# A change to a kernel

A Trainium2 kernel in raw Bass. Each change is traced through the code before it is run; then its result is given, and at the end why.

## The inputs

From the reference program:

~~~python
D_MODEL = 2048
BATCH = 1
SEQ = 256
DEPTH = 2
N_MIXERS = 2
N_S5 = (DEPTH + 1) // 2
N_DSA = DEPTH // 2
S5_GROUP = 16
S5_GROUPS = D_MODEL // S5_GROUP
S5_STATE = 64
DT_MIN = 0.001
DT_MAX = 0.1
N_HEADS = 16
HEAD_DIM = D_MODEL // N_HEADS
IDX_HEADS = 16
IDX_DIM = 64
TOPK_MAX = 256
Q_BLOCK = 128
ROPE_THETA = 10000.0
DSA_IN = 3 * D_MODEL + IDX_HEADS * IDX_DIM + IDX_HEADS + IDX_DIM
D_FF = ((8 * D_MODEL // 3 + 255) // 256) * 256
ALPHA = (2.0 * DEPTH) ** 0.25
BETA = (8.0 * DEPTH) ** -0.25
LN_EPS = 1e-5
kernel_name = "hybrid_s5_dsa_deepnorm_adaln"
_drawn_inputs = setup_inputs
def setup_inputs(seed: int = 0) -> dict:
    key = jax.random.key(seed)
    ks = jax.random.split(key, 24)
    f32 = jnp.float32
    D = D_MODEL
    def nrm(k, shape, scale):
        return jax.random.normal(k, shape, f32) * scale
    x = nrm(ks[0], (BATCH, SEQ, D), 1.0)
    c = nrm(ks[1], (BATCH, D), 1.0)
    positions = (jax.random.randint(ks[2], (BATCH, 1), 0, 4096) + jnp.arange(SEQ)[None, :]).astype(jnp.int32)
    ada_w = nrm(ks[3], (DEPTH, D, 6 * D), 0.1 * D ** -0.5)
    ada_b = nrm(ks[4], (DEPTH, 6 * D), 0.01)
    ln_g = 1.0 + nrm(ks[5], (DEPTH, 2, D), 0.02)
    ln_b = nrm(ks[6], (DEPTH, 2, D), 0.02)
    s5_in_w = nrm(ks[7], (N_S5, D, D), D ** -0.5)
    n_idx = jnp.arange(S5_STATE, dtype=f32)
    s5_a_re = -0.5 * jnp.exp(nrm(ks[8], (N_S5, S5_GROUPS, S5_STATE), 0.05))
    s5_a_im = math.pi * n_idx + nrm(ks[9], (N_S5, S5_GROUPS, S5_STATE), 0.05)
    s5_log_dt = jax.random.uniform(ks[10], (N_S5, S5_GROUPS), f32, math.log(DT_MIN), math.log(DT_MAX))
    s5_b_re = nrm(ks[11], (N_S5, S5_GROUPS, S5_STATE, S5_GROUP), (2 * S5_GROUP) ** -0.5)
    s5_b_im = nrm(ks[12], (N_S5, S5_GROUPS, S5_STATE, S5_GROUP), (2 * S5_GROUP) ** -0.5)
    s5_c_re = nrm(ks[13], (N_S5, S5_GROUPS, S5_GROUP, S5_STATE), S5_STATE ** -0.5)
    s5_c_im = nrm(ks[14], (N_S5, S5_GROUPS, S5_GROUP, S5_STATE), S5_STATE ** -0.5)
    s5_d = nrm(ks[15], (N_S5, D), 1.0)
    s5_glu_w = nrm(ks[16], (N_S5, D, 2 * D), D ** -0.5)
    s5_glu_w = s5_glu_w.at[:, :, :D].multiply(BETA)
    s5_glu_b = nrm(ks[17], (N_S5, 2 * D), 0.01)
    dsa_in_w = nrm(ks[18], (N_DSA, D, DSA_IN), D ** -0.5)
    dsa_out_w = nrm(ks[19], (N_DSA, D, D), BETA * D ** -0.5)
    ffn_w_in = nrm(ks[20], (DEPTH, D, 2 * D_FF), D ** -0.5)
    ffn_w_out = nrm(ks[21], (DEPTH, D_FF, D), BETA * D_FF ** -0.5)
    return {"x": x, "c": c, "positions": positions, "ada_w": ada_w, "ada_b": ada_b,
            "ln_g": ln_g, "ln_b": ln_b, "s5_in_w": s5_in_w, "s5_a_re": s5_a_re, "s5_a_im": s5_a_im,
            "s5_log_dt": s5_log_dt, "s5_b_re": s5_b_re, "s5_b_im": s5_b_im, "s5_c_re": s5_c_re,
            "s5_c_im": s5_c_im, "s5_d": s5_d, "s5_glu_w": s5_glu_w, "s5_glu_b": s5_glu_b,
            "dsa_in_w": dsa_in_w, "dsa_out_w": dsa_out_w, "ffn_w_in": ffn_w_in, "ffn_w_out": ffn_w_out}
def setup_inputs(seed=0):
    import zlib
    import numpy as np
    out = dict(_drawn_inputs(seed))
    spreads = {}
    factors = {'ada_b': 4.95,
     's5_a_re': 64.0,
     's5_a_im': 36.584,
     's5_log_dt': 37.856,
     's5_b_re': 48.496,
     's5_b_im': 51.208,
     's5_c_re': 49.584,
     's5_c_im': 49.576,
     's5_glu_b': 8.0}
    for name, (base, spread) in spreads.items():
        noise = np.random.default_rng([zlib.crc32(name.encode()), seed]).standard_normal(out[name].shape)
        drawn = base * np.exp(spread * noise) if base else spread * noise
        out[name] = __import__('jax').numpy.asarray(drawn.astype(out[name].dtype))
    for name, factor in factors.items():
        out[name] = (out[name] * factor).astype(out[name].dtype)
    return out
~~~

## The kernel

This version passes the check below. Parts that the changes do not touch are left out, as marked.

~~~python
from contextlib import ExitStack
import numpy as np
import concourse.bass as bass
from concourse import mybir
F32 = mybir.dt.float32
F32R = mybir.dt.float32r
I32 = mybir.dt.int32
ALU = mybir.AluOpType
ACT = mybir.ActivationFunctionType
AXX = mybir.AxisListType.X
ds = bass.ds
P = 128
SEQ = 256
TOK = SEQ // P
D = 2048
KT = D // P
DEPTH = 2
HEADS = 16
HD = D // HEADS
IDX_HEADS = 16
IDX_DIM = 64
TOPK = min(256, SEQ // 4)
D_FF = 5632
GROUPS = 128
GSIZE = 16
STATE = 64
ALPHA = (2.0 * DEPTH) ** 0.25
LN_EPS = 1e-5
# ... lines 29 to 34 stand in the diff
AW = 512
AU = D // P
VUNITS = HALVES * AU
FRONT = 2 * VUNITS
COLS = 5 * VUNITS
CRING = 8
MIXED = FRONT - AU
# ... lines 42 to 49 left out
CHUNKS = SEQ // 2
# ... lines 51 to 62 left out
def shape_constants():
    out = np.zeros((P, 98 + P), np.float32)
    for at, dim in ((0, HD), (HD // 2, IDX_DIM)):
# ... lines 66 to 72 left out
def build(nc, x, c, positions, ada_w, ada_b, ln_g, ln_b, s5_in_w, s5_a_re, s5_a_im, s5_log_dt, s5_b_re, s5_b_im,
          s5_c_re, s5_c_im, s5_d, s5_glu_w, s5_glu_b, dsa_in_w, dsa_out_w, ffn_w_in, ffn_w_out, consts, out):
    ctx = ExitStack()
    with ctx:
# ... lines 77 to 82 left out
        for name, size in (("xz", 16 * K), ("aT_hi", 16 * K), ("aT_lo", 16 * K), ("w_raw", 16 * K), ("w_hi", 16 * K),
                           ("w_lo", 16 * K), ("hT_hi", 16 * K), ("hT_lo", 16 * K), ("growA", 8 * K), ("growB", 8 * K),
# ... lines 85 to 89 left out
        ctx.enter_context(nc.sbuf_tensor("slab", [P, top[0] // 4], F32))
# ... lines 91 to 93 left out
        hT_hi = at("hT_hi", "hT_hi", [P, KT, SEQ], F32R)
        hT_lo = at("hT_lo", "hT_lo", [P, KT, SEQ], F32R)
        aT_hi = at("aT_hi", "aT_hi", [P, KT, SEQ], F32R)
        aT_lo = at("aT_lo", "aT_lo", [P, KT, SEQ], F32R)
        w_raw = at("w_raw", "w_raw", [P, RING, UK, NB])
        w_hi = at("w_hi", "w_hi", [P, RING, UK, NB], F32R)
        w_lo = at("w_lo", "w_lo", [P, RING, UK, NB], F32R)
        w_hi_more = at("w_hi_more", "uT", [P, RING, UK, NB], F32R)
        w_lo_more = at("w_lo_more", "ada_raw", [P, RING, UK, NB], F32R)
        last_row = at("last_row", "hT_hi", [P, 4, 2, NB])
# ... lines 104 to 129 left out
        soft = at("soft", "small", [P, 4, 4], plus=640)
# ... lines 131 to 183 left out
        qkT = at("qkT", "aT_hi", [P, 2 * HEADS, SEQ])
# ... lines 185 to 194 left out
        logit = at("logit", "stgA", [P, 4, SEQ])
        probT = at("probT", "stgB", [P, 2, SEQ])
        prob = [at("prob0", "stgB", [P, SEQ], plus=2 * K), at("prob1", "stgB", [P, SEQ], plus=3 * K),
                at("prob2", "phase", [P, SEQ], plus=2 * K), at("prob3", "sin", [P, SEQ])]
        PS = [ctx.enter_context(nc.psum_tensor("psA", [P, TOK, NB], F32)),
              ctx.enter_context(nc.psum_tensor("psB", [P, TOK, NB], F32))]
        T = ctx.enter_context(nc.psum_tensor("psT", [P, 2, NB], F32))
        M = ctx.enter_context(nc.psum_tensor("psM", [P, 2, NB], F32))
        keys = M[:, 0, SEQ:2 * SEQ].rearrange("p (t c) -> p t c", t=TOK)
        def sem(name):
            return ctx.enter_context(nc.semaphore(name))
        w_landed = [sem(f"w_landed{n}") for n in range(RING)]
        w_hi_ready, w_lo_ready, w_used = sem("w_hi_ready"), sem("w_lo_ready"), sem("w_used")
# ... lines 208 to 230 left out
        lg_read = sem("lg_read")
        lg_full, lg_ready, exp_done, p_ready, pT_full, pT_ready, o_full, o_hi, o_ready = (
            sem("lg_full"), sem("lg_ready"), sem("exp_done"), sem("p_ready"), sem("pT_full"), sem("pT_ready"),
            sem("o_full"), sem("o_hi"), sem("o_ready"))
# ... lines 235 to 249 left out
        for layer in range(DEPTH):
# ... lines 251 to 257 left out
            for part, n in enumerate(parts):
                ada = [[[(1, 4, 3)], [(0, 4, 8)], [(0, 3, 14)]], [[(1, 4, 24)], [], []]][layer][part]
                z_ada = [[[(0, 2, 6)], [(0, 2, 12)], []], [[(0, 1, 27)], [], []]][layer][part]
                runs += [Run("ff", n, ffn_w_in[layer], (done * NB, D_FF + done * NB), layer=layer, part=part, ada=ada,
                             before="ln" if part == 0 else None),
# ... lines 263 to 266 left out
        attn_out = next(r for r in runs if r.before == "attention")
        key_run = next(r for r in runs if r.kind == "ki")
        READ_AT, WEIGH_AT = 5, 7
        unit = turn = hs = aT_parts = norms = 0
        roped = 1
        use = [0, 0]
# ... lines 273 to 289 left out
        UNITS, TURNS, NORMS = unit, turn, norms
# ... lines 291 to 298 left out
        for r in runs:
            for i in range(r.n):
                for n in range(r.per):
# ... lines 302 to 305 left out
        def high(u):
            return w_hi[:, slots[u]] if slots[u] < RING else w_hi_more[:, slots[u] - RING]
        def low(u):
            return w_lo[:, slots[u]] if slots[u] < RING else w_lo_more[:, slots[u] - RING]
# ... lines 310 to 314 left out
        def filled_to(r):
            return r.unit + r.n * r.per if r is s5_in or splits_last(r) else UNITS
# ... lines 317 to 320 left out
        def not_gates(q):
            return sum(streamed(k)[3] is None for k in range(q))
        def ada_at(n, per):
            return [k for k in range(AU) if 1 + k * (per - 5) // AU == n]
        def ada_spread(r, i, n):
            c0, count, free = r.dense
            total = r.n * r.per - free
            return [divmod(e, AU) for e in range(count * AU) if e * total // (count * AU) == i * r.per + n]
        def ada_units(r, i, n):
# ... lines 330 to 332 left out
            return [(q, k) for k in ada_at(n, r.per)] if q is not None else []
        def ada_ended(r, i, n, later):
            if r.dense:
                at_ = i * r.per + n - later
                return [r.dense[0] + c for c, k in ada_spread(r, 0, at_) if k == AU - 1] if at_ >= 0 else []
            q = chunk_of(r, i)
            return [q] if q is not None and n == r.per - 5 + later else []
        def col_place(a):
            if a < FRONT:
                half, n = divmod(a, VUNITS)
                return n % 2, n // 2, half
            v, n = divmod(a, VUNITS)
            k, half = divmod(n, HALVES)
# ... lines 346 to 362 left out
        def heads_by(step):
            first = min(max(3 * (step - WEIGH_AT), 0), IDX_HEADS)
            second = min(max((5 * (step - WEIGH_AT - 11) + 1) // 2, 0), IDX_HEADS)
            return first + second
        def input_bank(n, g):
            if n > 4:
                q = 4 * (n - 4) + g
                return (PS[0], PS[1], T)[q // 2 % 3][:, q % 2]
            return (T, M)[g // 2][:, g % 2] if n % 2 else PS[g // 2][:, g % 2]
# ... lines 372 to 374 left out
            n = c - 1 + LEAD * half
            if n < LEAD:
                return 3 * n + 3
            if n < CHUNKS - 1:
                return 3 * LEAD + 6 * (n - LEAD) + 5 + half
            return 3 * LEAD + 6 * (CHUNKS - 1 - LEAD) + 3 * (n - CHUNKS + 2)
        def states_of(n, g):
# ... lines 382 to 392 stand in the diff
            if r is s5_in and i + s == 0:
                return r.unit + crossed.index((r.units - 1, 0)) + 1
            return r.unit + i * r.per + (s + 1) * r.units
        def cols(i, s):
            return slice(i * (2 * NB) + s * NB, i * (2 * NB) + s * NB + NB)
        block = ctx.enter_context(nc.Block())
        @block.sync
        def _(sp):
# ... lines 401 to 427 left out
            def w_unit(r, i, n):
                s, k = divmod(n, r.units)
                if r is s5_in and i == 0:
                    k, s = crossed[n]
                row = r.row + k * UK * P
                col = r.col[s] + i * r.step
                slot = (r.unit + i * r.per + n) % RING
                sp.dma_start(w_raw[:, slot, :, 0:r.width],
                             r.w[row:row + UK * P, col:col + r.width].rearrange("(k p) n -> p k n", p=P)
# ... lines 437 to 446 left out
            for n in range(8):
                if n < RING:
                    sp.wait_ge(col_used, MIXED - CRING + n + 1)
                else:
                    sp.wait_ge(w_lo_ready, n - RING + 1)
                w_unit(s5_in, 0, n)
                for a in range(MIXED + sum(beside[:max(0, n - 1)]), MIXED + sum(beside[:n])):
                    col_unit(a)
            for r in runs:
                if r is glu:
                    sp.wait_ge(w_lo_ready, glu.unit)
# ... lines 458 to 462 left out
                for i in range(r.n):
                    q = chunk_of(r, i)
                    for n in range(r.per):
                        u = r.unit + i * r.per + n
                        if r is glu and i == 0 and n < RING:
                            sp.wait_ge(col_used, glu_after(n))
                        elif r is glu and i == 0 and n == r.units - 1:
                            sp.wait_ge(w_lo_ready, u - RING + 2)
                        elif u >= 8 and not (r is glu and i == 0 and n == r.units):
                            sp.wait_ge(w_lo_ready, u - RING + 1)
                        if u >= 8:
                            w_unit(r, i, n)
                        if r.dense and i * r.per + n >= 2:
                            for q_, k in ada_units(r, 0, i * r.per + n - 2):
                                ada_unit(q_, k)
                        if q is not None:
                            first = r is glu and i == 0
                            if first and n == RING:
                                sp.wait_ge(y_full, len(PIECES))
                            if i == 1 and n == 0 and r.before == "ln":
                                sp.wait_ge(w_used, product(r, 0, 0))
# ... lines 484 to 495 left out
        def _(pool):
# ... lines 497 to 518 left out
            for r in runs:
# ... lines 520 to 532 left out
                if r.kind == "v":
# ... lines 534 to 536 left out
                    nc.gpsimd.affine_select(out=causal[:], in_=causal[:], compare_op=ALU.is_ge, fill=0.0, base=0,
                                            pattern=[[P, TOK], [-1, SEQ]], channel_multiplier=1).then_inc(constants, 1)
# ... lines 539 to 548 left out
            pool.wait_ge(w_used, runs[-1].unit)
# ... lines 550 to 555 left out
        def _(act):
            sent = [0]
            def hi_unit(u):
                act.wait_ge(w_landed[u % RING], (u // RING + 1) * 16)
                if tenants[u] >= 0:
                    act.wait_ge(w_used, tenants[u] + 1)
# ... lines 562 to 566 left out
                else:
                    nc.scalar.activation(high(u), w_raw[:, u % RING], ACT.Copy).then_inc(w_hi_ready, 1)
                sent[0] = u + 1
            def hi_to(place, most, end):
                for u in ready_at(sent[0], place, most, end):
                    hi_unit(u)
# ... lines 573 to 590 left out
            def read_row(half):
                act.wait_ge(col_used, (half + 1) * VUNITS)
                nc.scalar.activation(front_row[:, half], M[:, 0], ACT.Copy).then_inc(rows_read, 1)
# ... lines 594 to 603 left out
            def h_high(g):
                act.wait_ge(T_free, s5_in.hturn + g + 1)
                nc.scalar.activation(hT_hi[:, 4 * g:4 * g + 4], staged[g % 2][:], ACT.Copy).then_inc(h_hi, 1)
# ... lines 607 to 619 left out
            def half_h(r, t, g):
# ... lines 621 to 632 left out
                nc.scalar.activation(hT_hi[:, 4 * g:4 * g + 4, t * P:(t + 1) * P], h32, ACT.Copy).then_inc(h_hi, 1)
            def across(r):
                new = next_of(r)
                finish(r, r.n - 1, 0)
                end = r.unit + r.n * r.per
                hi_to(end - r.units, r.units, end)
# ... lines 639 to 642 left out
                u = new.unit
# ... lines 644 to 660 left out
                hi_to(u + new.units - 1, AHEAD, UNITS)
            def read_T(r, i, k, dst, hi=False):
                act.wait_ge(T_full, r.turn + i * r.turns + (k + 1))
                n = dst.shape[1] if len(dst.shape) > 2 else 1
                src = T[:].rearrange("p a (b t) -> p (a b) t", t=SEQ)
                src = src[:, 0:n] if len(dst.shape) > 2 else src[:, 0]
                ins = nc.scalar.activation(dst, src, ACT.Copy)
                ins.then_inc(T_hi if hi else T_free, 1)
# ... lines 669 to 672 left out
            def g_high(k):
                act.wait_ge(gelu_done, 2 + k // 4)
                nc.scalar.activation(hT_hi[:, 2 * k:2 * k + 2], uT[:, 2 * k:2 * k + 2], ACT.Copy).then_inc(g_hi, 1)
            def s5():
                act.wait_ge(w_used, glu.unit)
# ... lines 678 to 688 left out
                nc.scalar.activation(late_row[:, 0], M[:, 1], ACT.Copy).then_inc(rows_read, 1)
                for n in range(2):
                    hi_unit(glu.unit + n)
                act.wait_ge(col_used, glu_after(13))
                hi_unit(glu.unit + 2)
                act.wait_ge(col_used, 5 * VUNITS)
                nc.scalar.activation(late_row[:, 1], M[:, 0], ACT.Copy).then_inc(rows_read, 1)
# ... lines 696 to 699 left out
                hi_unit(glu.unit + 3)
# ... lines 701 to 703 left out
            def relu_heads(step):
                for n in range(heads_by(step), heads_by(step + 1)):
                    t, h = divmod(n, IDX_HEADS)
                    act.wait_ge(idx_full, n + 1)
                    if n >= 2:
                        act.wait_ge(idx_read, n - 1)
                    nc.scalar.activation(relu[:, n % 2, 0:(t + 1) * P], (T, M)[h // 2 % 2][:, h % 2, 0:(t + 1) * P],
# ... lines 711 to 724 stand in the diff
                        nc.scalar.activation(prob[a % 4][:, 0:N], logit[:, a % 4, 0:N], ACT.Exp, bias=soft[:, a % 4, 1:2],
# ... lines 726 to 732 stand in the diff
            def finish(r, i, s):
                if r.kind in ("u", "v") or (r.kind == "ff" and s == 0):
                    act.wait_ge(w_used, product(r, i, s))
                if r.kind == "u":
                    nc.scalar.activation(stg[s][:], PS[s][:], ACT.Copy).then_inc(ps_free[s], 1)
                if r.kind == "ff" and s == 0:
                    act.wait_ge(ps_free[1], r.use[1] + i)
                    nc.scalar.activation(stg[0][:], PS[0][:], ACT.Silu).then_inc(ps_free[0], 1)
# ... lines 741 to 743 left out
                if r.kind == "v":
                    nc.scalar.activation(v[:, :, cols(i, s)], PS[s][:], ACT.Copy).then_inc(ps_free[s], 1)
                if r.kind == "ki":
                    act.wait_ge(w_used, product(r, 0, 0))
                    nc.scalar.activation(kiT[0:r.width], M[0:r.width, 0, 0:SEQ], ACT.Copy).then_inc(key_raw, 1)
            def turned(r, i, s):
                if r.kind == "u":
                    read_T(r, i, s, uT[:, i * 8 + s * 4:i * 8 + s * 4 + 4])
                if r.kind == "rope":
                    read_T(r, i, s, qkT[:, i * 8 + s * 4:i * 8 + s * 4 + 4])
# ... lines 754 to 757 left out
                if r.kind == "ff" and s == 1:
                    read_T(r, i, 0, aT_hi[:, 4 * i:4 * i + 4], hi=True)
                if r.kind == "ki" and s == 0:
                    read_T(r, i, 0, kiT[:])
            for r in runs:
                if r.before == "s5":
                    s5()
                elif r.before == "attention":
                    attention()
                if r is s5_in:
                    act.wait_ge(dve_prep, 19)
                    hi_to(0, AHEAD, UNITS)
                    for n in range(r.per):
                        if n == 14:
                            finish(r, 0, 0)
                        hi_to(n, 2, UNITS)
# ... lines 774 to 778 left out
                for i in range(r is s5_in, r.n):
                    u = r.unit + i * r.per
                    last = closing(r, i)
                    for n in range(r.per):
                        if split(r, i, n // r.units):
                            continue
# ... lines 785 to 788 left out
                        hi_to(u + n, 2, filled_to(r))
# ... lines 790 to 793 left out
                        if r.kind == "v":
                            relu_heads(i * r.per + n)
# ... lines 796 to 803 left out
        def _(vec):
            V = nc.vector
            chain = [0]
            def link(ins):
                chain[0] += 1
                ins.then_inc(dve, 1)
                vec.wait_ge(dve, chain[0])
            sent = [0]
            def lo_unit(u):
                vec.wait_ge(w_hi_ready, u + 1)
                if key_run.unit <= u < key_run.unit + key_run.per:
                    part = (slice(None), slice(None), slice(0, key_run.width))
                    V.tensor_tensor(low(u)[part], w_raw[:, u % RING][part], high(u)[part].bitcast(F32), ALU.subtract
                                    ).then_inc(w_lo_ready, 1)
                else:
                    V.tensor_tensor(low(u), w_raw[:, u % RING], high(u).bitcast(F32), ALU.subtract).then_inc(w_lo_ready, 1)
                sent[0] = u + 1
            def lo_to(place, most, end):
                for u in ready_at(sent[0], place, most, end):
                    lo_unit(u)
# ... lines 824 to 993 left out
            def half_lo(r, t, g):
                vec.wait_ge(h_hi, r.h0 + 4 * t + g + 1)
                tok = slice(t * P, (t + 1) * P)
                V.tensor_tensor(hT_lo[:, 4 * g:4 * g + 4, tok], stg[g % 2][:, t].rearrange("p (b t) -> p b t", t=P),
                                hT_hi[:, 4 * g:4 * g + 4, tok].bitcast(F32), ALU.subtract).then_inc(h_ready, 1)
            def half_finish(r, norm, t):
                if t == 0:
                    vec.wait_ge(half_full, norm + 1)
                else:
                    vec.wait_ge(w_used, product(r, r.n - 1, 1))
# ... lines 1004 to 1115 left out
            def g_low(k):
                vec.wait_ge(g_hi, k + 1)
                V.tensor_tensor(hT_lo[:, 2 * k:2 * k + 2].rearrange("p a t -> p (a t)"), uT[:, 2 * k:2 * k + 2].rearrange("p a t -> p (a t)"),
                                hT_hi[:, 2 * k:2 * k + 2].rearrange("p a t -> p (a t)").bitcast(F32), ALU.subtract).then_inc(s5_done, 1)
            def s5():
# ... lines 1121 to 1148 left out
                lo_unit(glu.unit + 3)
                for k in range(4, 8):
                    g_low(k)
            def rope(r, i, s, heads, half, table):
                vec.wait_ge(w_used, product(r, i, s))
# ... lines 1154 to 1158 left out
                for t in range(TOK):
                    at0 = t * half + (0 if table == "h" else 2 * (HD // 2))
                    shape = [P, heads, 2, half]
                    cosb, sinb = (w[:, at0:at0 + half].unsqueeze(1).unsqueeze(1).to_broadcast(shape) for w in (cos_t, sin_t))
                    src = keys if r is key_run else PS[s]
# ... lines 1164 to 1181 left out
            def weigh(n):
                t, h = divmod(n, IDX_HEADS)
                N = (t + 1) * P
                vec.wait_ge(idx_relu, n + 1)
                if h == 0:
                    V.tensor_scalar(score[:, 0, 0:N], relu[:, n % 2, 0:N], wic[:, t, 0:1], None, ALU.mult).then_inc(idx_read, 1)
                else:
                    vec.wait_ge(idx_read, n)
                    V.scalar_tensor_tensor(out=score[:, 0, 0:N], in0=relu[:, n % 2, 0:N], scalar=wic[:, t, h:h + 1],
                                           in1=score[:, 0, 0:N], op0=ALU.mult, op1=ALU.add).then_inc(idx_read, 1)
            def hide_later(t):
                N = (t + 1) * P
                vec.wait_ge(idx_read, (t + 1) * IDX_HEADS)
                link(V.tensor_tensor(score[:, 1, 0:N], score[:, 0, 0:N], causal[:, t, 0:N], ALU.mult))
                link(V.tensor_tensor(score[:, 0, 0:N], score[:, 1, 0:N], off[:, t, 0:N], ALU.add))
            def take_best(t, first, end):
                N = (t + 1) * P
                for k in range(first, end):
                    a, b = k % 2, 1 - k % 2
                    link(V.max(best[:], score[:, a, 0:N]))
                    link(V.match_replace(score[:, b, 0:N], best[:], score[:, a, 0:N], TAKEN))
            def select(t):
                N = (t + 1) * P
                a = TOPK // 8 % 2
                link(V.tensor_scalar(score[:, 1 - a, 0:N], score[:, a, 0:N], (MASKED + TAKEN) / 2, None, ALU.is_le))
                link(V.tensor_tensor(score[:, a, 0:N], score[:, 1 - a, 0:N], causal[:, t, 0:N], ALU.mult))
                link(V.tensor_scalar(selb[:, t, 0:N], score[:, a, 0:N], -1.0, UNSEEN, ALU.add, ALU.mult))
# ... lines 1209 to 1224 left out
                if late == 0:
                    hide_later(1)
                if 1 <= late <= 6:
                    take_best(1, (4 * late - 2) // 3, (4 * late + 2) // 3)
                if late == 7:
                    select(1)
            def attention():
# ... lines 1232 to 1259 stand in the diff
                        V.reciprocal(soft[:, b % 4, 3:4], soft[:, b % 4, 2:3]).then_inc(dve, 1)
                        chain[0] += 1
# ... lines 1262 to 1272 stand in the diff
                o_lo(A // 4 - 1)
            def finish(r, i, s):
                full = r.use[s] + i + 1
                if r.kind == "z":
                    vec.wait_ge(w_used, product(r, i, s))
                    c = cols(i, s)
                    gate = 0 if r is attn_out else D
                    g = grow[:, gate + i * (2 * NB) + s * NB:gate + i * (2 * NB) + s * NB + NB].unsqueeze(1).to_broadcast([P, TOK, NB])
                    V.tensor_tensor(stg[s][:], PS[s][:], g, ALU.mult).then_inc(ps_free[s], 1)
# ... lines 1282 to 1287 left out
                if r.kind == "glu":
                    vec.wait_ge(w_used, product(r, i, s))
                    if s == 0:
                        vec.wait_ge(glub_landed, i * 32 + 32)
                    V.tensor_tensor(stg[s][:], PS[s][:], glub[:, s].unsqueeze(1).to_broadcast([P, TOK, NB]), ALU.add
# ... lines 1293 to 1301 left out
                if r.kind == "ff" and s == 1:
                    vec.wait_ge(ps_free[0], r.use[0] + i + 1)
                    vec.wait_ge(w_used, product(r, i, 1))
                    V.tensor_tensor(stg[1][:], stg[0][:], PS[1][:], ALU.mult).then_inc(ps_free[1], 1)
# ... lines 1306 to 1314 left out
            for r in runs:
                if r.before == "s5":
                    s5()
                elif r.before == "attention":
                    attention()
                if r is s5_in:
# ... lines 1321 to 1323 left out
                    lo_to(0, AHEAD, UNITS)
                    for n in range(r.per):
                        lo_to(n, 2, UNITS)
# ... lines 1327 to 1333 left out
                for i in range(r is s5_in, r.n):
                    u = r.unit + i * r.per
                    last = closing(r, i)
                    for n in range(r.per):
                        if split(r, i, n // r.units):
                            continue
# ... lines 1340 to 1343 left out
                        lo_to(u + n, 2, filled_to(r))
                        if r.before == "ln" and i == 0 and n in (9, 11, 13, 15):
                            affine(r.norm, (n - 9) // 2, ALPHA)
                        if r is glu and i == 0 and n == 4:
                            add_columns(2, M[:, 1])
                            add_columns(3, M[:, 0])
                        for c, kk in ada_units(r, i, n):
                            ada_unit(c, kk)
# ... lines 1352 to 1365 left out
        def _(pe):
            MM = nc.tensor.matmul
# ... lines 1368 to 1486 left out
            def crossing():
                pe.wait_ge(act_prep, 29)
                for n in range(s5_in.per):
# ... lines 1490 to 1499 left out
                    pe.wait_ge(w_lo_ready, n + 1)
                    hi, lo = operands(s5_in, 0, s, k)
                    for t in range(TOK):
                        ins = products(s5_in, s, k, t, n, hi, lo)
                    ins.then_inc(w_used, 1)
            def inputs(n):
# ... lines 1506 to 1512 left out
                for f2 in range(2):
                    f = 2 * n + f2
                    for ri in range(2):
                        for d in range(2):
                            for g in range(4):
                                rows, c0 = slice(32 * g, 32 * g + 32), (2 * f2 + ri) * CHUNKS
                                ins = MM(input_bank(n, g)[:, c0 + d:c0 + CHUNKS], Btab[d][ri][rows, f, :],
                                         uT[rows, f, d:SEQ - d:2], start=f2 + ri + d == 0,
                                         stop=f2 + ri + d == 3, tile_position=(32 * g, 0))
                ins.then_inc(bu_full, 1)
            def outputs(n, between, pairs):
                half, c0 = PIECES[n]
                def place(f, d):
# ... lines 1526 to 1529 left out
                    return PS[f // 4][:, f // 2 % 2, at0:at0 + HALF]
                per = 4 if half else 2
                for f in range(8 * half, 8 * half + 8):
                    MM(place(f, 1), K0[:, f], uT[:, f, 2 * c0 + 1:2 * (c0 + HALF):2], start=n != 2 and f % per == 0, stop=False)
                pe.wait_ge(rec, rec_after(half, c0 + HALF - 1))
                for f in range(8 * half, 8 * half + 8):
                    for d in range(2):
                        for ri in range(2):
                            for g in range(4):
                                rows = slice(32 * g, 32 * g + 32)
                                ins = MM(place(f, d)[rows], Ctab[d][ri][:, f, rows], st[:, c0:c0 + HALF, half, g, ri, f % 8],
                                         start=False, stop=n > 0 and f % per == per - 1 and d + ri == 2)
# ... lines 1542 to 1545 left out
            def s5():
# ... lines 1547 to 1560 left out
                for j in range(4):
                    if j == 2:
                        pe.wait_ge(gate_done, 2)
                    MM(T[:, j % 2], ident[:, 32 * j:32 * j + 1].to_broadcast([P, P]), gate_row[:], start=True, stop=True
# ... lines 1565 to 1569 left out
            def scores(step):
                for n in range(heads_by(step + 1), heads_by(step + 2)):
                    t, h = divmod(n, IDX_HEADS)
                    N = (t + 1) * P
                    if n == 0:
                        pe.wait_ge(T_free, attn_out.turn)
# ... lines 1576 to 1579 left out
                    MM((T, M)[h // 2 % 2][:, h % 2, 0:N], qiT[rows, h // 2, t * P:(t + 1) * P], kiT[rows, 0:N],
                       start=True, stop=True).then_inc(idx_full, 1)
            def key_products(k, u, hi, lo):
                for kk in range(UK):
                    kt = k * UK + kk
                    for m, (a_, b_) in enumerate(((hi, high(u)), (hi, low(u)), (lo, high(u)))):
                        ins = MM(M[0:key_run.width, 0, 0:SEQ], b_[:, kk, 0:key_run.width], a_[:, kt], start=kt == 0 and m == 0,
                                 stop=kt == KT - 1 and m == 2)
# ... lines 1588 to 1591 left out
                    ins = nc.tensor.transpose(keys[:, t, 0:key_run.width], kiT[0:key_run.width, t * P:(t + 1) * P],
                                              ident[0:key_run.width, 0:key_run.width])
                ins.then_inc(key_turned, 1)
            def attention():
                pe.wait_ge(ps_free[0], attn_out.use[0])
                pe.wait_ge(ps_free[1], attn_out.use[1])
                A = TOK * HEADS
# ... lines 1599 to 1610 stand in the diff
                    if 3 <= a < A + 3:
                        b = a - 3
# ... lines 1613 to 1632 stand in the diff
                    turn_T(r.turn + i * r.turns + (s + 1), [ready], lambda t, j: stg[s][:, t, j * P:(j + 1) * P])
                if r.kind == "ff" and s == 1:
                    turn_T(r.turn + i + 1, [(ps_free[1], r.use[1] + i + 1)], lambda t, j: stg[1][:, t, j * P:(j + 1) * P])
                if r.kind == "ki":
                    pe.wait_ge(rope_ready, r.roped + 1)
                    pe.wait_ge(T_free, r.turn)
                    for t in range(TOK):
                        ins = nc.tensor.transpose(T[:, 0, t * P:(t + 1) * P], stg[0][:, t, 0:P], ident[:])
                    ins.then_inc(T_full, 1)
            def operands(r, i, s, k, t=None):
                if r.kind == "z" and r.before is None:
                    pe.wait_ge(T_free, ff_turn + k // 2 + 1)
                    return aT_hi, aT_lo
# ... lines 1646 to 1652 stand in the diff
                    pe.wait_ge(h_ready, r.h0 + 4 * (TOK - 1 if t is None else t) + k // 2 + 1)
                return hT_hi, hT_lo
            def products(r, s, k, t, u, hi, lo):
                tok = slice(t * P, (t + 1) * P)
                for kk in range(UK):
                    kt = k * UK + kk
                    for m, (a_, b_) in enumerate(((hi, high(u)), (hi, low(u)), (lo, high(u)))):
                        ins = MM(PS[s][:, t, 0:r.width], a_[:, kt, tok], b_[:, kk, 0:r.width], start=kt == 0 and m == 0,
                                 stop=k == r.units - 1 and kk == UK - 1 and m == 2)
                return ins
            def across(r):
# ... lines 1664 to 1666 left out
                for t in range(TOK):
                    for k in range(r.units):
                        if t == 0:
                            pe.wait_ge(w_lo_ready, u + k + 1)
                        elif new and k >= 4:
                            half_turn(new, 0, k - 4)
                        ins = products(r, 1, k, t, u + k, *operands(r, i, 1, k))
                        if t == 1:
                            ins.then_inc(w_used, 1)
# ... lines 1676 to 1680 left out
                for t in range(TOK):
                    for k in range(new.units):
# ... lines 1683 to 1688 left out
                        if t == 0:
                            pe.wait_ge(w_lo_ready, new.unit + k + 1)
                        ins = products(new, 0, k, t, new.unit + k, *operands(new, 0, 0, k, t))
                        if t == 1:
                            ins.then_inc(w_used, 1)
            for r in runs:
                if r is s5_in:
                    crossing()
                elif r.before == "s5":
                    s5()
                elif r.before == "attention":
                    attention()
                for i in range(r is s5_in, r.n):
                    u = r.unit + i * r.per
                    last = closing(r, i)
                    for n in range(r.per):
                        s, k = divmod(n, r.units)
                        if split(r, i, s):
                            continue
                        if last and n == (READ_AT if last[0] is key_run else 3):
                            turn(*last, last[0].blocks - 1)
                        if n == 1 and last and last[0] is key_run:
                            turn_keys()
                        if r is s5_in and n == 1:
                            turn(r, 0, 0)
                        if s == 1 and k == 3:
                            turn(r, i, 0)
# ... lines 1716 to 1721 stand in the diff
                        hi, lo = operands(r, i, s, k)
                        if r is key_run:
                            ins = key_products(k, u + n, hi, lo)
                        else:
                            for t in range(TOK):
                                ins = products(r, s, k, t, u + n, hi, lo)
                        ins.then_inc(w_used, 1)
# ... lines 1729 to 1732 left out
                        if r.kind == "v":
                            scores(i * r.per + n)
# ... lines 1735 to 1742 left out
def kernel(**inputs):
# ... lines 1744 to 1753 left out
    args.append(nc.dram_tensor("out", (1, SEQ, D), F32, kind="ExternalOutput").ap())
# ... lines 1755 to 1757 left out
~~~

## The check

Each version is built for the chip and then run in the instruction-level simulator with its race detector on. The run must end, and the outputs must be finite and agree with the reference within bounds. A version can fail by a data race, a semaphore race, a deadlock, NaN or inf, wrong values, a read of memory that it has not written, or a refusal by the build. The simulator fills memory that was never written with NaN and refuses most reads of bytes that still belong to an earlier tile. The race detector takes semaphore waits and drains, with what follows from them, as order. Queue order serves between TensorE's matmuls and transposes, except in the row-tile case below; on another engine it does not order a compute instruction's write after an earlier compute instruction's read, whatever the distance. It also counts as data races, when nothing orders them, two engines on one PSUM bank and 32-partition quadrant, reads included; two matmuls from different row tiles of one tiling mode into one bank and quadrant; and two Pool instructions in which different Q7 cores both read or both write the same 16 partitions, the cores being counted from each operand's start partition. A wait on an engine's compute instruction covers its earlier compute instructions. Most reads of SBUF or PSUM bytes last written under another tensor's name are refused, padding included.

## Change 1, to the kernel above

~~~diff
--- before.py
+++ after.py
@@ -29,6 +29,10 @@
 ROPE_THETA = 10000.0
 NB = 512
 UK = 2
+EARLY = 4
+EARLY_AT = (12, 20)
+FLOW = 3
+LATE_LO = 4
 RING = 4
 CW = 1024
 HALVES = D // CW
@@ -382,11 +386,24 @@
             bank = input_bank(n, g).rearrange("p (f r c) -> p c r f", f=2, r=2)
             half, f = divmod(2 * n, 8)
             return st[:, :, half, g, :, f:f + 2], bank
+        def step_of(a):
+            g, rest = divmod(a, 4 * TOK)
+            t, h = divmod(rest, 4)
+            return t, 4 * g + h
+        def keys_of(a):
+            return (step_of(a)[0] + 1) * P
         def closing(r, i):
             if i:
                 return r, i - 1
             before = runs.index(r) - 1
             return None if r.before or before < 0 else (runs[before], runs[before].n - 1)
+        def logit_bank(a):
+            return PS[1][:, a // 2 % 2, a % 2 * SEQ:(a % 2 + 1) * SEQ]
+        def early_products(a):
+            per = 6 * UK
+            first, second = (min(max(FLOW * (a - s), 0), EARLY // 2 * per) for s in EARLY_AT)
+            before = [min(max(FLOW * (a - 1 - s), 0), EARLY // 2 * per) for s in EARLY_AT]
+            return sum(before), first + second
         def closes(r):
             return r is runs[-1] or bool(runs[runs.index(r) + 1].before)
         def product(r, i, s):
@@ -711,14 +728,15 @@
                                          ACT.Relu, scale=IDX_DIM ** -0.5).then_inc(idx_relu, 1)
             def attention():
                 A = TOK * HEADS
+                hi_to(attn_out.unit, 1, UNITS)
                 for a in range(A + 3):
                     if 2 <= a < A + 2:
                         b = a - 2
-                        N = (b // HEADS + 1) * P
+                        N = keys_of(b)
                         act.wait_ge(pT_full, b + 1)
                         nc.scalar.activation(probT[:, b % 2, 0:N], T[:, b % 2, 0:N], ACT.Copy).then_inc(pT_ready, 1)
                     if a < A:
-                        N = (a // HEADS + 1) * P
+                        N = keys_of(a)
                         act.wait_ge(lg_ready, a + 1)
                         if a >= 4:
                             act.wait_ge(pT_full, a - 3)
@@ -726,7 +744,7 @@
                                              accum_out=soft[:, a % 4, 2:3]).then_inc(exp_done, 1)
                     if a >= 6 and a % 4 == 2:
                         g = (a - 6) // 4
-                        t, h = divmod(4 * g, HEADS)
+                        t, h = step_of(4 * g)
                         act.wait_ge(o_full, g + 1)
                         nc.scalar.activation(hT_hi[:, h:h + 4, t * P:(t + 1) * P],
                                              M[:, g % 2].rearrange("p (h t) -> p h t", t=P), ACT.Copy).then_inc(o_hi, 1)
@@ -1232,28 +1250,23 @@
                 vec.wait_ge(T_full, attn_out.turn)
                 A = TOK * HEADS
                 def o_lo(g):
-                    t, h = divmod(4 * g, HEADS)
+                    t, h = step_of(4 * g)
                     vec.wait_ge(o_hi, g + 1)
                     V.tensor_tensor(hT_lo[:, h:h + 4, t * P:(t + 1) * P], M[:, g % 2].rearrange("p (h t) -> p h t", t=P),
                                     hT_hi[:, h:h + 4, t * P:(t + 1) * P].bitcast(F32), ALU.subtract).then_inc(o_ready, 1)
                 for a in range(A + 2):
+                    if a == LATE_LO:
+                        lo_to(attn_out.unit, 1, UNITS)
                     if a >= 9 and a % 4 == 1:
                         o_lo((a - 9) // 4)
                     if a < A:
-                        t = a // HEADS
-                        N = (t + 1) * P
+                        t, h = step_of(a)
+                        N = keys_of(a)
                         vec.wait_ge(lg_full, a + 1)
                         if a >= 4:
                             vec.wait_ge(exp_done, a - 3)
-                        V.scalar_tensor_tensor(out=logit[:, a % 4, 0:N], in0=PS[a % 2][:, a // 2 % 2, 0:N], scalar=HD ** -0.5,
+                        V.scalar_tensor_tensor(out=logit[:, a % 4, 0:N], in0=logit_bank(a)[:, 0:N], scalar=HD ** -0.5,
                                                in1=selb[:, t, 0:N], op0=ALU.mult, op1=ALU.add).then_inc(lg_read, 1)
-                    if 1 <= a <= A:
-                        b = a - 1
-                        N = (b // HEADS + 1) * P
-                        vec.wait_ge(lg_read, b + 1)
-                        V.reduce_max(soft[:, b % 4, 0:1], logit[:, b % 4, 0:N], AXX).then_inc(dve, 1)
-                        chain[0] += 1
-                        largest = chain[0]
                     if a >= 2:
                         b = a - 2
                         vec.wait_ge(exp_done, b + 1)
@@ -1262,11 +1275,11 @@
                         inverse = chain[0]
                     if 1 <= a <= A:
                         b = a - 1
-                        vec.wait_ge(dve, largest)
-                        V.tensor_scalar(soft[:, b % 4, 1:2], soft[:, b % 4, 0:1], -1.0, None, ALU.mult).then_inc(lg_ready, 1)
+                        vec.wait_ge(lg_read, b + 1)
+                        V.reduce_max(soft[:, b % 4, 1:2], logit[:, b % 4, 0:keys_of(b)], AXX, negate=True).then_inc(lg_ready, 1)
                     if a >= 2:
                         b = a - 2
-                        N = (b // HEADS + 1) * P
+                        N = keys_of(b)
                         vec.wait_ge(dve, inverse)
                         V.tensor_scalar(prob[b % 4][:, 0:N], prob[b % 4][:, 0:N], soft[:, b % 4, 3:4], None, ALU.mult
                                         ).then_inc(p_ready, 1)
@@ -1599,12 +1612,37 @@
                 pe.wait_ge(idx_relu, TOK * IDX_HEADS)
                 pe.wait_ge(chunk_stored, attn_out_chunks)
                 def logits(a):
-                    t, h = divmod(a, HEADS)
-                    N = (t + 1) * P
+                    t, h = step_of(a)
+                    N = keys_of(a)
                     if a >= 4:
                         pe.wait_ge(lg_read, a - 3)
-                    MM(PS[a % 2][:, a // 2 % 2, 0:N], qkT[:, h, t * P:(t + 1) * P], qkT[:, HEADS + h, 0:N],
+                    MM(logit_bank(a)[:, 0:N], qkT[:, h, t * P:(t + 1) * P], qkT[:, HEADS + h, 0:N],
                        start=True, stop=True).then_inc(lg_full, 1)
+                def values(b):
+                    t, h = step_of(b)
+                    pe.wait_ge(pT_ready, b + 1)
+                    if b % 4 == 0 and b >= 8:
+                        pe.wait_ge(o_ready, b // 4 - 1)
+                    for k in range(t + 1):
+                        ins = MM(M[:, b // 4 % 2, b % 4 * P:(b % 4 + 1) * P], v[:, k, h * P:(h + 1) * P],
+                                 probT[:, b % 2, k * P:(k + 1) * P], start=k == 0, stop=k == t)
+                    if b % 4 == 3:
+                        ins.then_inc(o_full, 1)
+                def beside_attention(a):
+                    for e in range(*early_products(a)):
+                        k, rest = divmod(e, 6 * UK)
+                        t, rest = divmod(rest, 3 * UK)
+                        kk, m = divmod(rest, 3)
+                        kt, u = k * UK + kk, attn_out.unit + k
+                        if e % (6 * UK) == 0:
+                            pe.wait_ge(w_lo_ready, u + 1)
+                            hi, lo = operands(attn_out, 0, 0, k)
+                        else:
+                            hi, lo = hT_hi, hT_lo
+                        a_, b_ = ((hi, high(u)), (hi, low(u)), (lo, high(u)))[m]
+                        ins = MM(PS[0][:, t], a_[:, kt, t * P:(t + 1) * P], b_[:, kk], start=kt == 0 and m == 0, stop=False)
+                        if e % (6 * UK) == 6 * UK - 1:
+                            ins.then_inc(w_used, 1)
                 for a in range(A + 4):
                     if a < A:
                         logits(a)
@@ -1613,20 +1651,12 @@
                         pe.wait_ge(p_ready, b + 1)
                         if b >= 2:
                             pe.wait_ge(pT_ready, b - 1)
-                        for k in range(b // HEADS + 1):
+                        for k in range(step_of(b)[0] + 1):
                             ins = nc.tensor.transpose(T[:, b % 2, k * P:(k + 1) * P], prob[b % 4][:, k * P:(k + 1) * P], ident[:])
                         ins.then_inc(pT_full, 1)
                     if a >= 4:
-                        b = a - 4
-                        t, h = divmod(b, HEADS)
-                        pe.wait_ge(pT_ready, b + 1)
-                        if b % 4 == 0 and b >= 8:
-                            pe.wait_ge(o_ready, b // 4 - 1)
-                        for k in range(t + 1):
-                            ins = MM(M[:, b // 4 % 2, b % 4 * P:(b % 4 + 1) * P], v[:, k, h * P:(h + 1) * P],
-                                     probT[:, b % 2, k * P:(k + 1) * P], start=k == 0, stop=k == t)
-                        if b % 4 == 3:
-                            ins.then_inc(o_full, 1)
+                        values(a - 4)
+                    beside_attention(a)
             def turn(r, i, s):
                 if r.kind in ("u", "rope", "idx"):
                     ready = (ps_free[s], r.use[s] + i + 1) if r.kind == "u" else (rope_ready, r.roped + i * 2 + (s + 1))
@@ -1646,7 +1676,7 @@
                 if r.kind == "glu":
                     pe.wait_ge(s5_done, min(8, k + 1 + 8 * s + 8 * i))
                 elif r.before == "attention":
-                    pe.wait_ge(o_ready, (TOK - 1) * HEADS // 4 + k // 2 + 1)
+                    pe.wait_ge(o_ready, TOK * (k // 2 + 1))
                 elif r.before == "x":
                     pe.wait_ge(h_ready, r.h0 + k // 2 + 1)
                 elif r.before == "ln":
@@ -1716,6 +1746,8 @@
                         if r is glu and i == 0 and n == 3:
                             turn_row(2, M[:, 1], late_row[:, 0])
                             turn_row(3, M[:, 0], late_row[:, 1])
+                        if r is attn_out and i == 0 and n < EARLY:
+                            continue
                         if k == 0 and r.use[s] + i:
                             pe.wait_ge(ps_free[s], r.use[s] + i)
                         pe.wait_ge(w_lo_ready, u + (n + 1))
~~~

### Trace

1. The diff, hunk by hunk.
- Constants `EARLY`, `EARLY_AT`, `FLOW`, `LATE_LO`.
- Helpers: `step_of` and `keys_of` reorder the 32 attention steps. `logit_bank` moves logits into `PS[1]` only. `early_products` schedules output-projection products.
- ACT: `hi_to(attn_out.unit, 1, UNITS)` on entry; N and the `hT_hi` place follow the new order.
- DVE: `lo_to` at a = 4; the logit read uses `logit_bank`; `reduce_max(..., negate=True)` writes `soft[...,1:2]` and increments `lg_ready`. The old max and negate pair, with its `dve` increment and `largest` wait, is removed.
- PE: logits go to `logit_bank`; `values` is a function; `beside_attention` writes `PS[0]` and increments `w_used`.
- `operands` waits on `o_ready` at `TOK * (k // 2 + 1)`.
- The main loop skips `attn_out` units n < 4.

2. Step order. `step_of(a)` gives a = 0..3 as t 0, heads 0..3; a = 4..7 as t 1, heads 0..3; a = 8..11 as t 0, heads 4..7; a = 31 as t 1, head 15. All 32 pairs occur once. Groups of four keep one t and four adjacent heads, so `M[:, g % 2]` and `hT_hi[:, h:h + 4, ...]` still match. This closes.

3. Logit places. `psB` is `[P, TOK, NB]` in F32, so each `PS[1][:, j]` is 512 × 4 = 2048 bytes, one PSUM bank.
- a = 0: bank j = 0, columns 0..255.
- a = 1: bank j = 0, columns 256..511.
- a = 2 and 3: the two halves of bank j = 1.
- a = 4: bank j = 0, columns 0..255 again.
The former `PS[a % 2][:, a // 2 % 2]` gave four consecutive steps four different banks. The bytes stay disjoint, but two steps now share a bank.

4. Can PE write one half while DVE reads the other? The PE loop at a = 0 issues `logits(0)`, whose matmul increments `lg_full` to 1. The next guards are `3 <= a` and `a >= 4`, and both are false. `early_products(0)` is (0, 0), so `beside_attention(0)` issues nothing. At a = 1, `logits(1)` follows. Its only wait, `pe.wait_ge(lg_read, a - 3)`, stands under `if a >= 4`, so it goes out with no wait and writes bank 0, columns 256..383, on all 128 partitions.

DVE at a = 0 does `vec.wait_ge(lg_full, a + 1)`, which is 1, then reads `logit_bank(0)[:, 0:128]`: bank 0, columns 0..127, all partitions. The value 1 is reached when matmul 0 completes, so it covers matmul 0 and nothing of matmul 1. No wait makes matmul 1 follow the read, and none makes the read follow matmul 1.

5. Does it count as a conflict when the columns differ? The Trainium skill's PSUM page says a TensorE write and a VectorE read of one bank and quadrant collide even at disjoint columns, and that the hardware does not stall for it. The stated check also counts two engines on one bank and quadrant. Both accesses cover all four quadrants, so the suspicion stands.

6. Does the steady state escape? For a = 4, PE waits for `lg_read >= 1`, meaning logit 0 is read. The matmul writes bank 0 while logit 1, in the other half of bank 0, may be unread. DVE reads logit 1 on `lg_full >= 2`, which says nothing of matmul 4. A middle trip, a = 16, waits for `lg_read >= 13` (logit 12), while logit 13 shares its bank. The distance of four suited four separate banks. The other PE waits, such as `p_ready` for b = a - 4 at the tail of the previous trip, may order some later pairs. They cannot order trips 0 and 1, where none runs.

7. Softmax column. Removing the separate negate leaves `reduce_max` writing `soft[:, b % 4, 1:2]` after `lg_read >= b + 1`. The previous reader of that slot is the exponential of b - 4. DVE on trip a = b + 1 has waited for `exp_done >= a - 3 = b - 2`, so exponential b - 3 and all before it are done; on the last trip, a = 32, the wait for `exp_done >= 31` covers it. The removed `dve` increment goes with its `chain[0] += 1`, and `inverse` is still counted with the reciprocal. The counts agree.

8. Early products. For `EARLY_AT` 12, trip 12 gives nothing and trip 13 gives e = 0..2. Each unit has 12 products, so units 0 and 1 end at trip 20. Trip 21 starts e = 24 and trip 28 ends at e = 47. That is four units, matching the skip `n < EARLY` and four `w_used` increments. Each matmul goes to `PS[0][:, t]`, away from `PS[1]`. The skipped `ps_free` wait is replaced by `pe.wait_ge(ps_free[0], attn_out.use[0])` at the entry to `attention`.

9. Do those products block? At trip 13, `operands` waits for `o_ready >= 2`, groups 0 and 1. Group 1 ends with `values(7)` on PE trip 11; ACT copies it on its trip 10, and DVE's `o_lo(1)` is first on its trip 13. DVE's trip 12 needs `lg_full` 13, issued on PE trip 12. Nothing there needs PE past trip 13. At trip 21, `o_ready >= 4` needs `values(15)` from trip 19 and follows the same pattern. No cycle shows. `ready_at` and `AHEAD` are left out, so the number of weight units split early cannot be checked here.

10. Output operand wait. k reads kt 2k and 2k + 1, which lie in head group k // 2, and both t parts make 2 × (k // 2 + 1) groups. `TOK * (k // 2 + 1)` is that number, so this closes.

11. Weighing. The early products, the reordered groups and the shortened softmax chain hold up on the printed lines. The half-bank logits do not: matmul 1 writes the bank from which DVE reads logit 0, with no semaphore between them on any schedule. It is met on the first attention trips, before the early products start. The forecast is a data race by a PSUM bank conflict between TensorE and VectorE.

Verdict before the run: it fails with a data race (chance of passing: 4 in 100).

### Result

The version failed with a data race.

~~~text
PsumBankConflict: PSUM bank conflict (core 0): DVE READ(psB) and the earlier PE WRITE(psB) both use PSUM bank 2, partitions 0-31, and nothing orders them: the earlier instruction is PE instruction #7419 and engine DVE is only synchronized with PE instructions through #7418.
Prior Instruction I-20862 :  PE Matmult out=[dt.float32@psB_set+256:[[1024, 128], [1, 128]]] in=[dt.float32@qkT_153_set+4352:[[8192, 128], [1, 128]], dt.float32@qkT_153_set+256:[[8192, 128], [1, 128]]] start_tensor_calc=True stop_tensor_calc=True tile_size=(128, 128) tile_position=(0, 0)  update:S[lg_full]++1
Current Instruction I-10751 : DVE TensorScalarPtr wait:S[lg_full]>=1 out=[dt.float32@logit_164_set:[[1024, 128], [1, 128]]] in=[dt.float32@psB_set:[[1024, 128], [1, 128]], 0.08838834764831845, dt.float32@selb_157_set:[[512, 128], [1, 128]]] op0=AluOpType.mult reverse0=False op1=AluOpType.add reverse1=False apply_transpose=False is_tensor_scalar_addr=False is_scalar_tensor_tensor=True is_tensor_tensor_scan=False negate_second_output=False  update:S[lg_read]++1
~~~

## Trying a fix

Steps 3 to 6 found this fault. PE #7419 is `logits(1)` at `psB_set+256`; the DVE read of `logit_bank(0)` is synchronized only through #7418. The repair tried here is to give consecutive steps separate banks and tie each reused bank to its previous read, steady state included.

~~~diff
--- before.py
+++ after.py
@@ -399,5 +399,5 @@
             return None if r.before or before < 0 else (runs[before], runs[before].n - 1)
         def logit_bank(a):
-            return PS[1][:, a // 2 % 2, a % 2 * SEQ:(a % 2 + 1) * SEQ]
+            return PS[1][:, a % 2, 0:SEQ]
         def early_products(a):
             per = 6 * UK
@@ -1615,6 +1615,6 @@
                     t, h = step_of(a)
                     N = keys_of(a)
-                    if a >= 4:
-                        pe.wait_ge(lg_read, a - 3)
+                    if a >= 2:
+                        pe.wait_ge(lg_read, a - 1)
                     MM(logit_bank(a)[:, 0:N], qkT[:, h, t * P:(t + 1) * P], qkT[:, HEADS + h, 0:N],
                        start=True, stop=True).then_inc(lg_full, 1)
~~~

Step a writes bank `a % 2` only after `lg_read` reaches a - 1, so logit a - 2 is read; the DVE read waits for its own matmul and the next write waits for that read. The tighter wait needs only DVE trip a - 2, whose ACT and PE needs end at PE trip a - 4, so no cycle shows. `PS[0]` stays free. The left-out weight schedule, met by the early products, is the main remaining risk. Chance of passing: 86 in 100.

The patched version passed the check.

The run confirms that the patched version is free of the fault under the check; it was not run on a chip. It cures the fault: neighbouring steps use two banks, and logits 2 and 3 give up running ahead of the reads. From a = 4 the new wait adds no order beyond `p_ready`. The forecast's "PE needs end at PE trip a - 4" is false: `lg_full` >= a - 1 needs trip a - 2.

## Why change 1 failed

The deciding rule is one engine at a time per PSUM bank and quadrant, whatever the columns; the check states it, and so does the Trainium skill's PSUM page. On trn2 that page reports `PSUM_COLLISION` and mostly wrong read data for such a pair, so a chip is exposed too. Before the change, `PS[a % 2][:, a // 2 % 2, 0:N]` gave four steps four banks.

The trace in hindsight. Step 4 decided it, and step 5 supplied the bank rule. Step 6 is false in its examples. At the tail of trip 3 PE waits for `p_ready` >= 1, which DVE raises on its trip 2 after reading logits 0 to 2, so matmul 4 does follow the read of logit 1; matmul 16 follows the read of logit 13 in the same way. On the printed waits, what stays open later is each odd step's matmul against the read of the step before it, and the failing run shows only the first such pair. The patched version keeps the negated maximum and the early products, and it passes, which bears out steps 7 to 9 for the check. Step 9 left the number of early-split weight units open because `ready_at` and `AHEAD` are not printed; nothing in the verdict rested on it.

To carry over. When a change packs PSUM tiles that had banks of their own into halves of one bank, recheck that waits put each matmul before or after every other engine's access to that bank and quadrant, not only to its own columns.
